# Tensor-engine instructions pinned to program order, with the deferred HGRN score work paced and paired differently

A Trainium2 kernel in Tile, reviewed for correctness before it was run.

## The reference

~~~python
import jax, jax.numpy as jnp
from jax import lax
import numpy as np
D_MODEL = 2048
BATCH = 1
SEQ = 256
DEPTH = 1
N_MIXERS = 2
N_A_LAYERS = (DEPTH + N_MIXERS - 1) // N_MIXERS
N_B_LAYERS = DEPTH // N_MIXERS
HGRN_EXPAND = 128
HGRN_HEADS = D_MODEL // HGRN_EXPAND
HGRN_KEY_DIM = HGRN_HEADS * HGRN_EXPAND
HGRN_HEAD_V = D_MODEL // HGRN_HEADS
CHUNK = 64
CONV_WIDTH = 3
FFN_DIM = 5632
EPS = 1e-6
kernel_name = "bidir_hgrn2_shortconv_convffn_hybrid"
def rmsnorm(x, w):
    x32 = x.astype(jnp.float32)
    y = x32 * lax.rsqrt(jnp.mean(x32 * x32, axis=-1, keepdims=True) + EPS)
    return (y * w.astype(jnp.float32)).astype(x.dtype)
def dwconv3(z, w):
    L = z.shape[1]
    zp = jnp.pad(z, ((0, 0), (1, 1), (0, 0)))
    return w[0] * zp[:, :L] + w[1] * zp[:, 1:L + 1] + w[2] * zp[:, 2:]
def chunked_gated_recurrence(q, k, log_f, v):
    N, H, L, K = q.shape
    V = v.shape[-1]
    n_chunks = L // CHUNK
    def to_chunks(t):
        return t.reshape(N, H, n_chunks, CHUNK, t.shape[-1]).transpose(2, 0, 1, 3, 4)
    causal_in_chunk = jnp.tril(jnp.ones((CHUNK, CHUNK), dtype=bool))[:, :, None]
    def step(S, inp):
        qi, ki, gi, vi = inp
        b = jnp.cumsum(gi, axis=2)
        inter = jnp.einsum('nhtk,nhkv->nhtv', qi * jnp.exp(b), S)
        diff = b[:, :, :, None, :] - b[:, :, None, :, :]
        decay = jnp.exp(jnp.where(causal_in_chunk, diff, -jnp.inf))
        scores = jnp.einsum('nhtk,nhsk,nhtsk->nhts', qi, ki, decay)
        intra = jnp.einsum('nhts,nhsv->nhtv', scores, vi)
        b_last = b[:, :, -1]
        k_dec = ki * jnp.exp(b_last[:, :, None, :] - b)
        S_new = jnp.exp(b_last)[..., None] * S + jnp.einsum('nhck,nhcv->nhkv', k_dec, vi)
        return S_new, inter + intra
    S0 = jnp.zeros((N, H, K, V), jnp.float32)
    _, o = lax.scan(step, S0, (to_chunks(q), to_chunks(k), to_chunks(log_f), to_chunks(v)))
    return o.transpose(1, 2, 0, 3, 4).reshape(N, H, L, V)
def hgrn2_mixer(h, w_in, w_out, g_norm_w, lb_fwd, lb_bwd):
    B_, L, _ = h.shape
    K, D = HGRN_KEY_DIM, D_MODEL
    u = h @ w_in
    q, f_f, f_b, v, g = jnp.split(u, [K, 2 * K, 3 * K, 3 * K + D], axis=-1)
    q = jax.nn.silu(q)
    def gates(f_raw, lb):
        f = lb + (1.0 - lb) * jax.nn.sigmoid(f_raw.astype(jnp.float32))
        return 1.0 - f, jnp.log(f)
    k_f, lf_f = gates(f_f, lb_fwd)
    k_b, lf_b = gates(f_b, lb_bwd)
    def heads(t, d):
        return t.reshape(t.shape[0], L, HGRN_HEADS, d).transpose(0, 2, 1, 3).astype(jnp.float32)
    rev = lambda t: t[:, ::-1]
    qs = heads(jnp.concatenate([q, rev(q)], axis=0), HGRN_EXPAND)
    ks = heads(jnp.concatenate([k_f, rev(k_b)], axis=0), HGRN_EXPAND)
    ls = heads(jnp.concatenate([lf_f, rev(lf_b)], axis=0), HGRN_EXPAND)
    vs = heads(jnp.concatenate([v, rev(v)], axis=0), HGRN_HEAD_V)
    o = chunked_gated_recurrence(qs, ks, ls, vs)
    o = o[:B_] + o[B_:, :, ::-1]
    o = o.transpose(0, 2, 1, 3)
    gh = g.reshape(B_, L, HGRN_HEADS, HGRN_HEAD_V)
    o = rmsnorm(o, g_norm_w) * jax.nn.silu(gh.astype(jnp.float32))
    return o.reshape(B_, L, D).astype(h.dtype) @ w_out
def short_conv_mixer(h, w_in, w_conv, w_out):
    u = h @ w_in
    gate_b, gate_c, x_in = jnp.split(u, 3, axis=-1)
    z = dwconv3(gate_c * x_in, w_conv)
    return (gate_b * z) @ w_out
def conv_ffn(h, w_in, w_conv, w_out):
    up = dwconv3(h @ w_in, w_conv)
    gate, val = jnp.split(up, 2, axis=-1)
    return (jax.nn.silu(gate) * val) @ w_out
def setup_inputs(seed: int = 0) -> dict:
    key = jax.random.key(seed)
    ks = jax.random.split(key, 16)
    D, K, F = D_MODEL, HGRN_KEY_DIM, FFN_DIM
    nrm = lambda k, shape, scale: jax.random.normal(k, shape, jnp.float32) * scale
    return {
        "x": nrm(ks[0], (BATCH, SEQ, D), 1.0),
        "hgrn_w_in": nrm(ks[1], (N_A_LAYERS, D, 3 * K + 2 * D), D ** -0.5),
        "hgrn_w_out": nrm(ks[2], (N_A_LAYERS, D, D), D ** -0.5),
        "hgrn_gnorm": 1.0 + nrm(ks[3], (N_A_LAYERS, HGRN_HEAD_V), 0.02),
        "hgrn_lower_bounds": nrm(ks[4], (2, N_A_LAYERS, K), 1.0),
        "sconv_w_in": nrm(ks[5], (N_B_LAYERS, D, 3 * D), D ** -0.5),
        "sconv_w_conv": nrm(ks[6], (N_B_LAYERS, CONV_WIDTH, D), CONV_WIDTH ** -0.5),
        "sconv_w_out": nrm(ks[7], (N_B_LAYERS, D, D), D ** -0.5),
        "ffn_w_in": nrm(ks[8], (DEPTH, D, 2 * F), D ** -0.5),
        "ffn_w_conv": nrm(ks[9], (DEPTH, CONV_WIDTH, 2 * F), CONV_WIDTH ** -0.5),
        "ffn_w_out": nrm(ks[10], (DEPTH, F, D), F ** -0.5),
        "norm_pre_mix": 1.0 + nrm(ks[11], (DEPTH, D), 0.02),
        "norm_post_mix": 1.0 + nrm(ks[12], (DEPTH, D), 0.02),
        "norm_pre_ffn": 1.0 + nrm(ks[13], (DEPTH, D), 0.02),
        "norm_post_ffn": 1.0 + nrm(ks[14], (DEPTH, D), 0.02),
    }
def reference(x, hgrn_w_in, hgrn_w_out, hgrn_gnorm, hgrn_lower_bounds,
              sconv_w_in, sconv_w_conv, sconv_w_out,
              ffn_w_in, ffn_w_conv, ffn_w_out,
              norm_pre_mix, norm_post_mix, norm_pre_ffn, norm_post_ffn):
    lb = jnp.cumsum(jax.nn.softmax(hgrn_lower_bounds.astype(jnp.float32), axis=1), axis=1)
    lb = lb - lb[:, :1]
    for i in range(DEPTH):
        j = i // N_MIXERS
        h = rmsnorm(x, norm_pre_mix[i])
        if i % N_MIXERS == 0:
            m = hgrn2_mixer(h, hgrn_w_in[j], hgrn_w_out[j], hgrn_gnorm[j], lb[0, j], lb[1, j])
        else:
            m = short_conv_mixer(h, sconv_w_in[j], sconv_w_conv[j], sconv_w_out[j])
        x = x + rmsnorm(m, norm_post_mix[i])
        h = rmsnorm(x, norm_pre_ffn[i])
        x = x + rmsnorm(conv_ffn(h, ffn_w_in[i], ffn_w_conv[i], ffn_w_out[i]), norm_post_ffn[i])
    return x
_drawn_inputs = setup_inputs
def setup_inputs(seed=0):
    import zlib
    import numpy as np
    out = dict(_drawn_inputs(seed))
    spreads = {}
    factors = {'hgrn_gnorm': 3.392, 'norm_post_mix': 3.532, 'norm_pre_ffn': 3.352, 'norm_post_ffn': 4.829}
    for name, (base, spread) in spreads.items():
        noise = np.random.default_rng([zlib.crc32(name.encode()), seed]).standard_normal(out[name].shape)
        drawn = base * np.exp(spread * noise) if base else spread * noise
        out[name] = __import__('jax').numpy.asarray(drawn.astype(out[name].dtype))
    for name, factor in factors.items():
        out[name] = (out[name] * factor).astype(out[name].dtype)
    return out
~~~

## The kernel before

This version passed the check below.

~~~python
from collections import deque
from contextlib import ExitStack
import numpy as np
import concourse.bass as bass
import concourse.tile as tile
from concourse import mybir
from concourse._compat import with_exitstack
from concourse.masks import make_identity
F32 = mybir.dt.float32
F32R = mybir.dt.float32r
U8 = mybir.dt.uint8
AF = mybir.ActivationFunctionType
ALU = mybir.AluOpType
AX = mybir.AxisListType
P = 128
T = 256
D = 2048
KT = D // P
NH = 16
HG = 4
NG = NH // HG
FF = 5632
FT = FF // P
NJ = FF // 512
EPS = 1e-6
NLEV = 7
LOOK = 3
WARM = 18
ORDER = [(s, g) for g in range(NG - 1) for s in "qfbgv"][:-1]
ORDER += [("q", NG - 1), ("f", NG - 1), ("b", NG - 1), ("v", NG - 2), ("g", NG - 1), ("v", NG - 1)]
C_PRE = 0
C_PREF = C_PRE + KT
C_GN = C_PREF + KT
C_LB = C_GN + 1
C_CW = C_LB + 2 * NH
C_END = C_CW + 3 * 2 * FT
@with_exitstack
def encoder_layer(
    ctx: ExitStack,
    tc: tile.TileContext,
    x: bass.AP,
    w_in: bass.AP,
    w_o: bass.AP,
    w_up: bass.AP,
    w_dn: bass.AP,
    par: bass.AP,
    post: bass.AP,
    masks: bass.AP,
    out: bass.AP,
):
    nc = tc.nc
    V, S, G = nc.vector, nc.scalar, nc.gpsimd
    def pool(stack, name, bufs=1, **kw):
        return stack.enter_context(tc.tile_pool(name=name, bufs=bufs, **kw))
    const = pool(ctx, "const")
    small = pool(ctx, "small")
    wraw = pool(ctx, "wraw", 3)
    wspl = pool(ctx, "wspl", 4)
    astack = ExitStack()
    acts = pool(astack, "acts", side="right")
    ps_g = pool(ctx, "ps_g", 6, space=bass.MemoryType.PSUM)
    ps_t = pool(ctx, "ps_t", 2, space=bass.MemoryType.PSUM)
    def stile(n, name):
        return small.tile([P, n], F32, name=name, tag=name)
    prm = const.tile([P, C_END], F32, name="prm")
    ident = const.tile([P, P], F32, name="ident")
    mneg = const.tile([P, 2 * HG], F32, name="mneg")
    r1 = const.tile([P, T], F32, name="rt", tag="rt")
    x_v = x.rearrange("(m p) d -> p m d", p=P)
    out_v = out.rearrange("(m p) d -> p m d", p=P)
    chunks = []
    chunks += [(w_in, 4 * "qfbvg".index(s) + g, 4) for s, g in ORDER]
    chunks += [(w_o, n, 4) for n in range(4)]
    C_UP = len(chunks)
    chunks += [(w_up, c, 4) for j in range(NJ) for c in (j, NJ + j)]
    chunks += [(w_dn, n, NJ) for n in range(4)]
    subs = [(ci, s) for ci, (_, _, nkg) in enumerate(chunks) for s in range(2 * nkg)]
    raws, parts = {}, {}
    at = {"prep": 0, "use": 0, "chunk": 0, "load": 0}
    soon, later, extra = deque(), deque(), []
    def step():
        if soon or later:
            (soon or later).popleft()()
    def load(pieces=1):
        ci, s = subs[at["load"]]
        wd, c, _ = chunks[ci]
        raw = wraw.tile([P, 4, 512], F32, name="raw", tag="raw")
        src = wd[c, s // 2].rearrange("p (k n) -> p k n", n=512)
        w = 4 // pieces
        raws[ci, s // 2] = raw
        at["load"] += 2
        for i in range(pieces):
            nc.sync.dma_start(raw[:, w * i : w * i + w], src[:, w * i : w * i + w])
            yield
    def prep(upto):
        while at["prep"] < min(upto, len(subs)):
            i = at["prep"]
            if at["load"] <= i:
                list(load())
            ci, s = subs[i]
            src = raws[ci, s // 2][:, 2 * (s % 2) : 2 * (s % 2) + 2, :]
            pl, sfx = (extra[0], str(s)) if ci == C_UP - 1 and s >= 2 * chunks[ci][2] - 4 else (wspl, "")
            hi = pl.tile([P, 2, 512], F32R, name="whi", tag="whi" + sfx)
            lo = pl.tile([P, 2, 512], F32R, name="wlo", tag="wlo" + sfx)
            for j in [slice(0, 1), slice(1, 2)] if i == 0 else [slice(0, 2)]:
                S.copy(hi[:, j], src[:, j])
                V.tensor_tensor(lo[:, j], src[:, j], hi[:, j].bitcast(F32), op=ALU.subtract)
            parts[ci, s] = (hi, lo)
            at["prep"] += 1
    nop = lambda: None
    def flush():
        while soon or later:
            step()
    def gemm(xx, order="plain", need=None, pre=None, mid=None):
        ci = at["chunk"]
        at["chunk"] += 1
        nsub = 2 * chunks[ci][2]
        base = subs.index((ci, 0))
        both = lambda r: [(s, m) for s in r for m in range(2)]
        each = lambda r: [(s, m) for m in range(2) for s in r]
        if order == "plain":
            seq = both(range(nsub))
        elif order == "head":
            seq = each(range(4)) + both(range(4, nsub))
        else:
            seq = both(range(nsub - 4)) + each(range(nsub - 4, nsub))
        ps = [ps_g.tile([P, 512], F32, name="pg", tag="pg") for _ in range(2)]
        for s, m in seq:
            if s == need:
                flush()
            if pre and m == 0:
                pre(s)
            if order == "head" and s < 4:
                ahead = 4 + m * s
            elif order == "tail" and s >= nsub - 4 - LOOK:
                late = s - (nsub - 4)
                ahead = nsub + (min(0, 2 * late) if late < 0 else late + 1 if m == 0 else 4)
            else:
                ahead = s + (LOOK if ci else 1)
            prep(base + ahead)
            hi, lo = parts[ci, s]
            for j in range(2):
                k = 2 * s + j
                a, b = (xx[:, k, i, m * P : (m + 1) * P] for i in range(2))
                mm = nc.tensor.matmul(ps[m], a, hi[:, j, :], start=(k == 0), stop=False)
                if j == 0 and (order == "head" and s < 4 or order == "tail" and m == 1 and s >= nsub - 4):
                    tc.keep_in_program_order(mm)
                nc.tensor.matmul(ps[m], a, lo[:, j, :], start=False, stop=False)
                nc.tensor.matmul(ps[m], b, hi[:, j, :], start=False, stop=(k == 2 * nsub - 1))
            if m == 1 or order == "head" and s < 4:
                step()
            if mid and (s, m) == (nsub - 1, 0):
                mid(ps)
        return ps
    def gemm_t(xx, need=None, pre=None):
        ci = at["chunk"]
        at["chunk"] += 1
        nsub = 2 * chunks[ci][2]
        base = subs.index((ci, 0))
        ps = [ps_g.tile([P, 2, T], F32, name="pg", tag="pg") for _ in range(4)]
        for s in range(nsub):
            if s == need:
                flush()
            if pre:
                pre(s)
            prep(base + s + (LOOK if ci else 1))
            hi, lo = parts[ci, s]
            for n in range(4):
                cs = slice(n * P, (n + 1) * P)
                for j in range(2):
                    k = 2 * s + j
                    nc.tensor.matmul(ps[n], hi[:, j, cs], xx[:, k], start=(k == 0), stop=False)
                    last = k == 2 * nsub - 1
                    nc.tensor.matmul(ps[n][:, 0, :], lo[:, j, cs], xx[:, k, 0, :], start=False, stop=last)
            step()
        return ps
    def rsqrt_mean(dst, ss, n):
        V.tensor_scalar(dst, ss, 1.0 / n, EPS, op0=ALU.mult, op1=ALU.add)
        G.tensor_tensor(dst, dst, mneg[:, : dst.shape[1]], op=ALU.pow)
    def spread(rs, name):
        tp = ps_t.tile([P, 2, T], F32, name="tp", tag="tp")
        for m in range(2):
            a = rs[:, m : m + 1].broadcast_to([P, P])
            nc.tensor.matmul(tp[:, 0, m * P : (m + 1) * P], a, ident, start=True, stop=True)
        S.copy(name, tp[:, 0, :])
    def two_tiles(dst_fn, srcs, after=None):
        def one(i):
            tp = ps_t.tile([P, 2, T], F32, name="tp", tag="tp")
            for j in range(2):
                for m in range(2):
                    c0 = (2 * i + j) * P
                    nc.tensor.transpose(tp[:, j, m * P : (m + 1) * P], srcs[m][:, c0 : c0 + P], ident)
            dst_fn(i, tp)
            if i == 1 and after:
                after()
        soon.extend([lambda: one(0), lambda: one(1)])
    xx = acts.tile([P, KT, 2, T], F32R, name="xx", tag="xx")
    hstack = ExitStack()
    sstack = ExitStack()
    spool = pool(sstack, "start", side="right")
    xs = spool.tile([P, 2, D], F32, name="xs")
    def load_x(a, b):
        nc.sync.dma_start(xs[:, :, a:b], x_v[:, :, a:b])
    nc.sync.dma_start(prm[:, :C_CW], par[:, :C_CW])
    load_x(0, 256)
    first = load(4)
    next(first), next(first)
    load_x(256, 512)
    list(first)
    load_x(512, 1024)
    list(load(2))
    load_x(1024, 1536)
    load_x(1536, 2048)
    make_identity(nc, ident)
    G.memset(mneg, -0.5)
    def load_rest():
        nc.sync.dma_start(prm[:, C_CW:], par[:, C_CW:])
    warm = ps_t.tile([P, 2, T], F32, name="tp", tag="tp")
    for i in range(WARM):
        nc.tensor.transpose(warm[:, 0, :P], ident, ident)
    lbr = prm[:, C_LB : C_LB + 2 * NH].rearrange("p (n l) -> p n l", l=1)
    lmx, lex, lsm = (spool.tile([P, 2 * NH], F32, name=n) for n in ("lmx", "lex", "lsm"))
    lb, lb1 = stile(2 * NH, "lb"), stile(2 * NH, "lb1")
    V.tensor_reduce(lmx, lbr, axis=AX.X, op=ALU.max)
    V.tensor_tensor(lex, lbr.rearrange("p n l -> p (n l)"), lmx, op=ALU.subtract)
    S.activation(lex, lex, AF.Exp)
    V.tensor_reduce(lsm, lex.rearrange("p (n l) -> p n l", l=1), axis=AX.X, op=ALU.add)
    V.reciprocal(lsm, lsm)
    V.tensor_tensor(lex, lex, lsm, op=ALU.mult)
    V.tensor_tensor(lb, lex, lex, op=ALU.subtract)
    V.tensor_scalar(lb1, lb, -1.0, 1.0, op0=ALU.mult, op1=ALU.add)
    def split_x(k2):
        tp = ps_t.tile([P, 2, T], F32, name="tp", tag="tp")
        for j in range(2):
            k = 2 * k2 + j
            for m in range(2):
                nc.tensor.transpose(tp[:, j, m * P : (m + 1) * P], xs[:, m, k * P : (k + 1) * P], ident)
        for j in range(2):
            k = 2 * k2 + j
            w1 = prm[:, C_PRE + k : C_PRE + k + 1]
            S.activation(xx[:, k, 0, :], tp[:, j, :], AF.Copy, scale=w1)
        for j in range(2):
            k = 2 * k2 + j
            w1 = prm[:, C_PRE + k : C_PRE + k + 1]
            V.scalar_tensor_tensor(
                xx[:, k, 1, :], tp[:, j, :], w1, xx[:, k, 0, :].bitcast(F32), op0=ALU.mult, op1=ALU.subtract
            )
    ss1, rs1 = stile(8, "ss1"), stile(2, "rs1")
    def square_x(q):
        for m in range(2):
            jk = spool.tile([P, 512], F32, name="jk", tag="jk", bufs=2)
            i = 4 * m + q
            c = slice(q * 512, (q + 1) * 512)
            tc.keep_in_program_order(S.activation(jk, xs[:, m, c], AF.Square, accum_out=ss1[:, i : i + 1]))
    def mean_x():
        sx = stile(2, "sx")
        V.tensor_reduce(sx, ss1.rearrange("p (m q) -> p m q", q=4), axis=AX.X, op=ALU.add)
        rsqrt_mean(rs1, sx, D)
        soon.extend([nop, lambda: spread(rs1, r1)])
    split_x(0)
    split_x(1)
    ps0 = gemm_t(xx, pre=lambda s: split_x(s + 2) if 2 * s + 4 < KT else None)
    soon.extend([lambda q=q: square_x(q) for q in range(4)] + [mean_x])
    ps1 = gemm_t(xx)
    load_rest()
    sstack.close()
    opool = pool(hstack, "oacts", side="right")
    oo = opool.tile([P, KT, 2, T], F32R, name="oo")
    mk = opool.tile([P, NLEV - 1, P], U8, name="mk")
    nc.sync.dma_start(mk, masks.rearrange("p (l t) -> p l t", t=P))
    rstack = ExitStack()
    hp = pool(rstack, "hgrn")
    nat = pool(rstack, "nat", 2)
    nsub_h = 2 * HG
    def silu_nat(ps, m, dst):
        sg = nat.tile([P, 512], F32, name="sg", tag="sg")
        S.activation(sg, ps[m], AF.Sigmoid, scale=rs1[:, m : m + 1])
        V.scalar_tensor_tensor(dst, ps[m], rs1[:, m : m + 1], sg, op0=ALU.mult, op1=ALU.mult)
    st = {}
    def each_token(ps, dst, r):
        for i, p in enumerate(ps):
            z = dst[:, i, :]
            S.copy(z, p[:, 1, :])
            V.tensor_tensor(z, p[:, 0, :], z, op=ALU.add)
        V.tensor_tensor(dst, dst, r[:, None, :].broadcast_to([P, len(ps), T]), op=ALU.mult)
    def do_q(g):
        ps = gemm_t(xx) if g else ps0
        qT = hp.tile([P, HG, T], F32, name="qT", tag="qT")
        each_token(ps, qT, r1)
        sg = nat.tile([P, HG, T], F32, name="qn", tag="qn")
        S.activation(sg, qT, AF.Sigmoid)
        V.tensor_tensor(qT, qT, sg, op=ALU.mult)
        st["q", g] = qT
    def do_f(g, d):
        ps = gemm_t(xx) if g or d else ps1
        sn = nat.tile([P, HG, T], F32, name="qn", tag="qn")
        each_token(ps, sn, r1)
        S.activation(sn, sn, AF.Sigmoid)
        if d == 0:
            flush()
            st["f", g] = hp.tile([P, 2, HG, T], F32, name="f", tag="f")
            st["k", g] = hp.tile([P, 2, HG, T], F32, name="ks", tag="ks")
            st["d", g] = hp.tile([P, 2, HG, T], F32, name="qs", tag="qs")
        f, kk, qq = st["f", g][:, d], st["k", g][:, d], st["d", g][:, 1 - d]
        def put():
            for h in range(HG):
                c = d * NH + g * HG + h
                V.tensor_scalar(
                    f[:, h, :], sn[:, h, :], lb1[:, c : c + 1], lb[:, c : c + 1], op0=ALU.mult, op1=ALU.add
                )
        def rest():
            V.tensor_scalar(kk, f, -1.0, 1.0, op0=ALU.mult, op1=ALU.add)
            V.tensor_tensor(qq, st["q", g], f, op=ALU.mult)
        soon.extend([put, rest])
    def cut(t, off, dims):
        return bass.AP(t.tensor, t.offset + off, [list(t.ap[0])] + dims)
    def halves(t, m, c0=0, n=HG * T):
        return cut(t, c0, [[2 * m, n // (2 * m)], [HG * T + m, 2], [1, m]])
    def do_scores(g):
        q, ks, qs = st["q", g], st["k", g], st["d", g]
        Sd = hp.tile([P, nsub_h, P], F32, name="Sd", tag="Sd", bufs=2)
        So = [hp.tile([P, HG, P], F32, name="So", tag=f"So{d}", bufs=2) for d in range(2)]
        st["S", g] = (Sd, So)
        bp = [st["f", g]]
        kc = [None]
        def diag(i):
            if i == 0:
                kc[0] = hp.tile([P, HG, T], F32, name="kc", tag="kc")
                V.tensor_tensor(kc[0], ks[:, 0], ks[:, 1], op=ALU.add)
            sc = ps_t.tile([P, HG, P], F32, name="sc", tag="tp")
            for j in range(HG):
                h, b = (HG * i + j) // 2, (HG * i + j) % 2
                sl = slice(b * P, (b + 1) * P)
                nc.tensor.matmul(sc[:, j, :], kc[0][:, h, sl], q[:, h, sl], start=True, stop=True)
            V.tensor_tensor(
                Sd[:, HG * i : HG * i + HG, :], sc, ident[:, None, :].broadcast_to([P, HG, P]), op=ALU.mult
            )
            if i == 1:
                gather(1)
        def gather(m):
            kc[0] = hp.tile([P, HG, T], F32, name="kc", tag="kc")
            S.copy(kc[0].rearrange("p h (n two m) -> p (h n) two m", two=2, m=m), halves(ks, m))
        def level(lev):
            m = 1 << lev
            scs = []
            for i in range(2):
                sc = ps_t.tile([P, HG, P], F32, name="sc", tag="tp")
                for j in range(HG):
                    h, b = (HG * i + j) // 2, (HG * i + j) % 2
                    sl = slice(b * P, (b + 1) * P)
                    r = halves(qs, m, h * T + b * P, P)
                    nc.tensor.matmul(sc[:, j, :], kc[0][:, h, sl], r, start=True, stop=True)
                scs.append(sc)
            w = HG * T // m
            act = lambda t: cut(t, 0, [[HG * T + m, 2], [2 * m, w // 2], [1, m]])
            V.tensor_tensor(act(ks), act(ks), cut(bp[0], 1, [[w - 1, 2], [2, w // 2], [0, m]]), op=ALU.mult)
            if lev < NLEV - 1:
                gather(2 * m)
            V.tensor_tensor(act(qs), act(qs), cut(bp[0], w + 1, [[-(w + 1), 2], [2, w // 2], [0, m]]), op=ALU.mult)
            if lev < NLEV - 1:
                nbp = hp.tile([P, 2, w // 2], F32, name="bp", tag=f"bp{lev}")
                bv = cut(bp[0], 0, [[2, w], [1, 2]])
                V.tensor_tensor(nbp.rearrange("p d n -> p (d n)"), bv[:, :, 0], bv[:, :, 1], op=ALU.mult)
                bp[0] = nbp
            for i, sc in enumerate(scs):
                sd = Sd[:, HG * i : HG * i + HG, :]
                if lev == NLEV - 1:
                    S.copy(sd[:m, :, m:], sc[:m, :, m:])
                    S.copy(sd[m:, :, :m], sc[m:, :, :m])
                else:
                    V.copy_predicated(sd, mk[:, lev, None, :].broadcast_to([P, HG, P]), sc)
        def across(d):
            sc = ps_t.tile([P, HG, P], F32, name="sc", tag="tp")
            s0, t0 = d * P, (1 - d) * P
            for h in range(HG):
                nc.tensor.matmul(
                    sc[:, h, :], ks[:, d, h, s0 : s0 + P], qs[:, 1 - d, h, t0 : t0 + P], start=True, stop=True
                )
            S.copy(So[d], sc)
        later.extend([lambda: diag(0), lambda: diag(1)])
        later.extend([lambda lev=lev: level(lev) for lev in range(NLEV)])
        later.extend([lambda: across(0), lambda: across(1)])
    def do_g(g):
        ps = gemm(xx)
        sg = [nat.tile([P, 512], F32, name="gg", tag=f"gg{m}", bufs=1) for m in range(2)]
        for m in range(2):
            silu_nat(ps, m, sg[m])
        st["g", g] = sg
    def do_v(g):
        ps = gemm(xx)
        v = hp.tile([P, 2, 512], F32, name="v", tag="v")
        for m in range(2):
            S.activation(v[:, m, :], ps[m], AF.Copy, scale=rs1[:, m : m + 1])
        st["v", g] = v
    def do_o(g):
        (Sd, So), v, sg = st["S", g], st["v", g], st["g", g]
        og = []
        def one(b):
            o = ps_t.tile([P, HG, P], F32, name="sc", tag="tp")
            for h in range(HG):
                cs = slice(h * P, (h + 1) * P)
                nc.tensor.matmul(o[:, h, :], Sd[:, 2 * h + b, :], v[:, b, cs], start=True, stop=False)
                nc.tensor.matmul(o[:, h, :], So[1 - b][:, h, :], v[:, 1 - b, cs], start=False, stop=True)
            sso = small.tile([P, HG], F32, name="sso", tag="sso", bufs=2)
            sq = nat.tile([P, 512], F32, name="sg", tag="sg")
            for h in range(HG):
                S.activation(sq[:, h * P : (h + 1) * P], o[:, h, :], AF.Square, accum_out=sso[:, h : h + 1])
            ro = small.tile([P, HG], F32, name="ro", tag="ro", bufs=2)
            rsqrt_mean(ro, sso, P)
            t = nat.tile([P, 512], F32, name="og", tag="og")
            for h in range(HG):
                cs = slice(h * P, (h + 1) * P)
                V.scalar_tensor_tensor(t[:, cs], o[:, h, :], ro[:, h : h + 1], sg[b][:, cs], op0=ALU.mult, op1=ALU.mult)
            og.append(t)
        gn = prm[:, C_GN : C_GN + 1]
        def put(i, tp):
            sl = slice(g * HG + 2 * i, g * HG + 2 * i + 2)
            S.activation(oo[:, sl, 0, :], tp, AF.Copy, scale=gn)
            V.scalar_tensor_tensor(
                oo[:, sl, 1, :], tp, gn, oo[:, sl, 0, :].bitcast(F32), op0=ALU.mult, op1=ALU.subtract
            )
        soon.extend([lambda: one(0), lambda: one(1)])
        two_tiles(put, og)
    for part, g in ORDER:
        if part == "q":
            do_q(g)
        elif part == "f":
            do_f(g, 0)
        elif part == "b":
            do_f(g, 1)
            do_scores(g)
        elif part == "g":
            do_g(g)
        else:
            do_v(g)
            do_o(g)
    ps0 = gemm(oo, need=6)
    rstack.close()
    xpool = pool(ctx, "xpool")
    x2 = xpool.tile([P, 2, D], F32, name="x2")
    bstack = ExitStack()
    bpool = pool(bstack, "bpool", side="right")
    wp = bpool.tile([P, D], F32, name="wp")
    mw = bpool.tile([P, 2, D], F32, name="mw")
    nc.sync.dma_start(wp, post[0:1, :].broadcast_to([P, D]))
    nc.sync.dma_start(x2, x_v)
    def project(xx_, sfx, ps0, wp, mw, jp, done):
        ss = stile(8, "ss" + sfx)
        part = stile(2, "part" + sfx)
        rs = stile(2, "rs" + sfx)
        def take(n, m, ps):
            cs = slice(n * 512, (n + 1) * 512)
            jk = jp.tile([P, 512], F32, name="jk", tag="jk", bufs=2)
            i = 4 * m + n
            S.activation(jk, ps[m], AF.Square, accum_out=ss[:, i : i + 1])
            if n == 3:
                r = rs[:, m : m + 1]
                V.tensor_scalar(r, ss[:, i : i + 1], 1.0 / D, part[:, m : m + 1], op0=ALU.mult, op1=ALU.add)
                G.tensor_tensor(r, r, mneg[:, :1], op=ALU.pow)
            V.tensor_tensor(mw[:, m, cs], ps[m], wp[:, cs], op=ALU.mult)
            if n == 3:
                done(m, r)
        for n in range(4):
            if n < 3:
                ps = ps0 if n == 0 else gemm(xx_)
                take(n, 0, ps)
            else:
                V.tensor_reduce(part, ss.rearrange("p (m q) -> p m q", q=4)[:, :, :3], axis=AX.X, op=ALU.add)
                V.tensor_scalar(part, part, 1.0 / D, EPS, op0=ALU.mult, op1=ALU.add)
                ps = gemm(xx_, "tail", mid=lambda ps: take(3, 0, ps))
            take(n, 1, ps)
    hh = acts.tile([P, KT, 2, T], F32R, name="hh", tag="xx")
    ss2, sx2, rs2 = stile(8, "ss2"), stile(2, "sx2"), stile(2, "rs2")
    def mix_done(m, rs):
        ms = slice(m * P, (m + 1) * P)
        def add(n):
            cs = slice(n * 512, (n + 1) * 512)
            V.scalar_tensor_tensor(x2[:, m, cs], mw[:, m, cs], rs, x2[:, m, cs], op0=ALU.mult, op1=ALU.add)
        def split(n):
            if n < 3:
                add(n + 1)
            tp = ps_t.tile([P, 4, P], F32, name="tp", tag="tp")
            for j in range(4):
                nc.tensor.transpose(tp[:, j, :], x2[:, m, n * 512 + j * P : n * 512 + (j + 1) * P], ident)
            for j in range(4):
                k = 4 * n + j
                w1 = prm[:, C_PREF + k : C_PREF + k + 1]
                S.activation(hh[:, k, 0, ms], tp[:, j, :], AF.Copy, scale=w1)
            for j in range(4):
                k = 4 * n + j
                w1 = prm[:, C_PREF + k : C_PREF + k + 1]
                V.scalar_tensor_tensor(
                    hh[:, k, 1, ms], tp[:, j, :], w1, hh[:, k, 0, ms].bitcast(F32), op0=ALU.mult, op1=ALU.subtract
                )
        def square(n):
            jk = bpool.tile([P, 512], F32, name="jk", tag="jk", bufs=2)
            i = 4 * m + n
            c = slice(n * 512, (n + 1) * 512)
            tc.keep_in_program_order(S.activation(jk, x2[:, m, c], AF.Square, accum_out=ss2[:, i : i + 1]))
        sp[m] = [lambda n=n: split(n) for n in range(4)]
        sq[m] = [lambda n=n: square(n) for n in range(4)]
        add(0)
        if m == 0:
            soon.extend([nop] + sp[0][:2] + [nop])
        else:
            soon.extend([nop, sp[1][0], sp[1][1], sp[0][2], sp[1][2], sp[0][3], sp[1][3]])
            soon.extend([lambda n=n: (sq[0][n](), sq[1][n]()) for n in range(4)])
    sp, sq = {}, {}
    extra.append(bpool)
    project(oo, "m", ps0, wp, mw, bpool, mix_done)
    ps0 = gemm(hh, "head")
    flush()
    V.tensor_reduce(sx2, ss2.rearrange("p (m q) -> p m q", q=4), axis=AX.X, op=ALU.add)
    rsqrt_mean(rs2, sx2, D)
    r2 = const.tile([P, T], F32, name="rt", tag="rt")
    spread(rs2, r2)
    bstack.close()
    hstack.close()
    gpool = pool(ctx, "gpool")
    gg = gpool.tile([P, FT, 2, T], F32R, name="gg")
    cstack = ExitStack()
    cp = pool(cstack, "cp")
    fn = pool(cstack, "fn", 2)
    def up(c, done):
        ps = gemm_t(hh) if c else ps0
        acc = cp.tile([P, 4, T], F32, name="acc", tag="acc", bufs=2)
        def put(i, tp):
            for j in range(2):
                ct = 4 * c + 2 * i + j
                cw = [prm[:, C_CW + 3 * ct + r : C_CW + 3 * ct + r + 1] for r in range(3)]
                a, z = acc[:, 2 * i + j, :], tp[:, j, :]
                S.activation(a, z, AF.Copy, scale=cw[1])
            for j in range(2):
                ct = 4 * c + 2 * i + j
                cw = [prm[:, C_CW + 3 * ct + r : C_CW + 3 * ct + r + 1] for r in range(3)]
                a, z = acc[:, 2 * i + j, :], tp[:, j, :]
                V.scalar_tensor_tensor(a[:, 1:T], z[:, 0 : T - 1], cw[0], a[:, 1:T], op0=ALU.mult, op1=ALU.add)
                V.scalar_tensor_tensor(a[:, 0 : T - 1], z[:, 1:T], cw[2], a[:, 0 : T - 1], op0=ALU.mult, op1=ALU.add)
        if c == 0:
            un = [fn.tile([P, 512], F32, name="un", tag="un") for _ in range(2)]
            for m in range(2):
                S.activation(un[m], ps[m], AF.Copy, scale=rs2[:, m : m + 1])
            two_tiles(put, un, lambda: done(acc))
            return
        z = [fn.tile([P, 2, T], F32, name="un", tag="un") for _ in range(2)]
        for i in range(2):
            each_token(ps[2 * i : 2 * i + 2], z[i], r2)
        soon.extend([lambda: put(0, z[0]), lambda: put(1, z[1]), lambda: done(acc)])
    for j in range(NJ):
        gate = []
        def gate_done(a, gate=gate):
            S.activation(a, a, AF.Silu)
            gate.append(a)
        def val_done(a, gate=gate, j=j):
            sl = slice(4 * j, 4 * j + 4)
            V.tensor_tensor(a, gate[0], a, op=ALU.mult)
            S.copy(gg[:, sl, 0, :], a)
            V.tensor_tensor(gg[:, sl, 1, :], a, gg[:, sl, 0, :].bitcast(F32), op=ALU.subtract)
        up(j, gate_done)
        up(NJ + j, val_done)
    ps0 = gemm(gg, need=20)
    cstack.close()
    astack.close()
    dpool = pool(ctx, "dpool")
    wp2 = dpool.tile([P, D], F32, name="wp2")
    fw = dpool.tile([P, 2, D], F32, name="fw")
    nc.sync.dma_start(wp2, post[1:2, :].broadcast_to([P, D]))
    def ffn_done(m, rs):
        for n in range(4):
            cs = slice(n * 512, (n + 1) * 512)
            V.scalar_tensor_tensor(fw[:, m, cs], fw[:, m, cs], rs, x2[:, m, cs], op0=ALU.mult, op1=ALU.add)
            nc.sync.dma_start(out_v[:, m, cs], fw[:, m, cs])
    project(gg, "f", ps0, wp2, fw, dpool, ffn_done)
def _masks():
    s, t = np.arange(P)[:, None], np.arange(P)[None, :]
    m = [1 << lev for lev in range(NLEV - 1)]
    mk = np.stack([(s // (2 * i) == t // (2 * i)) & (s // i != t // i) for i in m], axis=1)
    return mk.astype(np.uint8).reshape(P, -1)
def _lay(inputs):
    f = lambda n: np.asarray(inputs[n])
    w_in, w_o = f("hgrn_w_in")[0], f("hgrn_w_out")[0]
    w_up, w_dn = f("ffn_w_in")[0], f("ffn_w_out")[0]
    def tiles(w):
        k, n = w.shape
        w = w.reshape(k // 512, 4, P, n // 512, 512).transpose(3, 0, 2, 1, 4)
        return np.ascontiguousarray(w).reshape(n // 512, k // 512, P, 4 * 512)
    cw = f("ffn_w_conv")[0].reshape(3, 2 * FT, P).transpose(2, 1, 0).reshape(P, -1)
    lbd = f("hgrn_lower_bounds")[:, 0].reshape(2, NH, P).transpose(2, 0, 1).reshape(P, -1)
    par = np.concatenate(
        [
            f("norm_pre_mix")[0].reshape(KT, P).T,
            f("norm_pre_ffn")[0].reshape(KT, P).T,
            f("hgrn_gnorm")[0][:, None],
            lbd,
            cw,
        ],
        axis=1,
    )
    post = np.concatenate([f("norm_post_mix"), f("norm_post_ffn")], axis=0)
    c = np.ascontiguousarray
    return {
        "x": c(f("x")[0]),
        "w_in": tiles(w_in),
        "w_o": tiles(w_o),
        "w_up": tiles(w_up),
        "w_dn": tiles(w_dn),
        "par": c(par),
        "post": c(post),
        "masks": _masks(),
    }
def kernel(**inputs):
    import concourse.bacc as bacc
    from concourse.bass_utils import run_bass_kernel_spmd
    nc = bacc.Bacc("TRN2", target_bir_lowering=False, num_devices=1)
    arrays, args = {}, []
    for name, a in _lay(inputs).items():
        arrays[f"in_{name}"] = a
        args.append(nc.dram_tensor(f"in_{name}", a.shape, mybir.dt.from_np(a.dtype), kind="ExternalInput").ap())
    args.append(nc.dram_tensor("out_0", (T, D), F32, kind="ExternalOutput").ap())
    with tile.TileContext(nc, schedule_with_timeline_sim=True) as tc:
        encoder_layer(tc, *args)
    r = run_bass_kernel_spmd(nc, [arrays], core_ids=[0])
    return r.results[0]["out_0"].reshape(1, T, D)
~~~

## The change

The change routes every matmul and transpose through two helpers, `mm` and `tr`, that mark the instruction with `tc.keep_in_program_order`, so the tensor engine runs exactly the sequence the code writes. Because the scheduler can no longer slide score matmuls into gaps, the background score work is spaced by hand. The two diagonal tiles run together and the two cross-block tiles run together. A `nop` step precedes each stage, so the vector and scalar engines get a whole GEMM sub-step to finish before the tensor engine needs their results.

~~~diff
--- before.py
+++ after.py
@@ -107,8 +107,12 @@
                 V.tensor_tensor(lo[:, j], src[:, j], hi[:, j].bitcast(F32), op=ALU.subtract)
             parts[ci, s] = (hi, lo)
             at["prep"] += 1
     nop = lambda: None
+    def mm(out, a, b, **kw):
+        return tc.keep_in_program_order(nc.tensor.matmul(out, a, b, **kw))
+    def tr(out, a):
+        return tc.keep_in_program_order(nc.tensor.transpose(out, a, ident))
     def flush():
         while soon or later:
             step()
     def gemm(xx, order="plain", need=None, pre=None, mid=None):
@@ -141,13 +145,11 @@
             hi, lo = parts[ci, s]
             for j in range(2):
                 k = 2 * s + j
                 a, b = (xx[:, k, i, m * P : (m + 1) * P] for i in range(2))
-                mm = nc.tensor.matmul(ps[m], a, hi[:, j, :], start=(k == 0), stop=False)
-                if j == 0 and (order == "head" and s < 4 or order == "tail" and m == 1 and s >= nsub - 4):
-                    tc.keep_in_program_order(mm)
-                nc.tensor.matmul(ps[m], a, lo[:, j, :], start=False, stop=False)
-                nc.tensor.matmul(ps[m], b, hi[:, j, :], start=False, stop=(k == 2 * nsub - 1))
+                mm(ps[m], a, hi[:, j, :], start=(k == 0), stop=False)
+                mm(ps[m], a, lo[:, j, :], start=False, stop=False)
+                mm(ps[m], b, hi[:, j, :], start=False, stop=(k == 2 * nsub - 1))
             if m == 1 or order == "head" and s < 4:
                 step()
             if mid and (s, m) == (nsub - 1, 0):
                 mid(ps)
@@ -168,11 +170,11 @@
             for n in range(4):
                 cs = slice(n * P, (n + 1) * P)
                 for j in range(2):
                     k = 2 * s + j
-                    nc.tensor.matmul(ps[n], hi[:, j, cs], xx[:, k], start=(k == 0), stop=False)
+                    mm(ps[n], hi[:, j, cs], xx[:, k], start=(k == 0), stop=False)
                     last = k == 2 * nsub - 1
-                    nc.tensor.matmul(ps[n][:, 0, :], lo[:, j, cs], xx[:, k, 0, :], start=False, stop=last)
+                    mm(ps[n][:, 0, :], lo[:, j, cs], xx[:, k, 0, :], start=False, stop=last)
             step()
         return ps
     def rsqrt_mean(dst, ss, n):
         V.tensor_scalar(dst, ss, 1.0 / n, EPS, op0=ALU.mult, op1=ALU.add)
@@ -180,17 +182,17 @@
     def spread(rs, name):
         tp = ps_t.tile([P, 2, T], F32, name="tp", tag="tp")
         for m in range(2):
             a = rs[:, m : m + 1].broadcast_to([P, P])
-            nc.tensor.matmul(tp[:, 0, m * P : (m + 1) * P], a, ident, start=True, stop=True)
+            mm(tp[:, 0, m * P : (m + 1) * P], a, ident, start=True, stop=True)
         S.copy(name, tp[:, 0, :])
     def two_tiles(dst_fn, srcs, after=None):
         def one(i):
             tp = ps_t.tile([P, 2, T], F32, name="tp", tag="tp")
             for j in range(2):
                 for m in range(2):
                     c0 = (2 * i + j) * P
-                    nc.tensor.transpose(tp[:, j, m * P : (m + 1) * P], srcs[m][:, c0 : c0 + P], ident)
+                    tr(tp[:, j, m * P : (m + 1) * P], srcs[m][:, c0 : c0 + P])
             dst_fn(i, tp)
             if i == 1 and after:
                 after()
         soon.extend([lambda: one(0), lambda: one(1)])
@@ -216,9 +218,9 @@
     def load_rest():
         nc.sync.dma_start(prm[:, C_CW:], par[:, C_CW:])
     warm = ps_t.tile([P, 2, T], F32, name="tp", tag="tp")
     for i in range(WARM):
-        nc.tensor.transpose(warm[:, 0, :P], ident, ident)
+        tr(warm[:, 0, :P], ident)
     lbr = prm[:, C_LB : C_LB + 2 * NH].rearrange("p (n l) -> p n l", l=1)
     lmx, lex, lsm = (spool.tile([P, 2 * NH], F32, name=n) for n in ("lmx", "lex", "lsm"))
     lb, lb1 = stile(2 * NH, "lb"), stile(2 * NH, "lb1")
     V.tensor_reduce(lmx, lbr, axis=AX.X, op=ALU.max)
@@ -233,9 +235,9 @@
         tp = ps_t.tile([P, 2, T], F32, name="tp", tag="tp")
         for j in range(2):
             k = 2 * k2 + j
             for m in range(2):
-                nc.tensor.transpose(tp[:, j, m * P : (m + 1) * P], xs[:, m, k * P : (k + 1) * P], ident)
+                tr(tp[:, j, m * P : (m + 1) * P], xs[:, m, k * P : (k + 1) * P])
         for j in range(2):
             k = 2 * k2 + j
             w1 = prm[:, C_PRE + k : C_PRE + k + 1]
             S.activation(xx[:, k, 0, :], tp[:, j, :], AF.Copy, scale=w1)
@@ -330,9 +332,9 @@
             sc = ps_t.tile([P, HG, P], F32, name="sc", tag="tp")
             for j in range(HG):
                 h, b = (HG * i + j) // 2, (HG * i + j) % 2
                 sl = slice(b * P, (b + 1) * P)
-                nc.tensor.matmul(sc[:, j, :], kc[0][:, h, sl], q[:, h, sl], start=True, stop=True)
+                mm(sc[:, j, :], kc[0][:, h, sl], q[:, h, sl], start=True, stop=True)
             V.tensor_tensor(
                 Sd[:, HG * i : HG * i + HG, :], sc, ident[:, None, :].broadcast_to([P, HG, P]), op=ALU.mult
             )
             if i == 1:
@@ -348,9 +350,9 @@
                 for j in range(HG):
                     h, b = (HG * i + j) // 2, (HG * i + j) % 2
                     sl = slice(b * P, (b + 1) * P)
                     r = halves(qs, m, h * T + b * P, P)
-                    nc.tensor.matmul(sc[:, j, :], kc[0][:, h, sl], r, start=True, stop=True)
+                    mm(sc[:, j, :], kc[0][:, h, sl], r, start=True, stop=True)
                 scs.append(sc)
             w = HG * T // m
             act = lambda t: cut(t, 0, [[HG * T + m, 2], [2 * m, w // 2], [1, m]])
             V.tensor_tensor(act(ks), act(ks), cut(bp[0], 1, [[w - 1, 2], [2, w // 2], [0, m]]), op=ALU.mult)
@@ -372,15 +374,16 @@
         def across(d):
             sc = ps_t.tile([P, HG, P], F32, name="sc", tag="tp")
             s0, t0 = d * P, (1 - d) * P
             for h in range(HG):
-                nc.tensor.matmul(
+                mm(
                     sc[:, h, :], ks[:, d, h, s0 : s0 + P], qs[:, 1 - d, h, t0 : t0 + P], start=True, stop=True
                 )
             S.copy(So[d], sc)
-        later.extend([lambda: diag(0), lambda: diag(1)])
-        later.extend([lambda lev=lev: level(lev) for lev in range(NLEV)])
-        later.extend([lambda: across(0), lambda: across(1)])
+        later.extend([nop, lambda: (diag(0), diag(1))])
+        for lev in range(NLEV):
+            later.extend([nop, lambda lev=lev: level(lev)])
+        later.extend([nop, lambda: (across(0), across(1))])
     def do_g(g):
         ps = gemm(xx)
         sg = [nat.tile([P, 512], F32, name="gg", tag=f"gg{m}", bufs=1) for m in range(2)]
         for m in range(2):
@@ -398,10 +401,10 @@
         def one(b):
             o = ps_t.tile([P, HG, P], F32, name="sc", tag="tp")
             for h in range(HG):
                 cs = slice(h * P, (h + 1) * P)
-                nc.tensor.matmul(o[:, h, :], Sd[:, 2 * h + b, :], v[:, b, cs], start=True, stop=False)
-                nc.tensor.matmul(o[:, h, :], So[1 - b][:, h, :], v[:, 1 - b, cs], start=False, stop=True)
+                mm(o[:, h, :], Sd[:, 2 * h + b, :], v[:, b, cs], start=True, stop=False)
+                mm(o[:, h, :], So[1 - b][:, h, :], v[:, 1 - b, cs], start=False, stop=True)
             sso = small.tile([P, HG], F32, name="sso", tag="sso", bufs=2)
             sq = nat.tile([P, 512], F32, name="sg", tag="sg")
             for h in range(HG):
                 S.activation(sq[:, h * P : (h + 1) * P], o[:, h, :], AF.Square, accum_out=sso[:, h : h + 1])
@@ -480,9 +483,9 @@
             if n < 3:
                 add(n + 1)
             tp = ps_t.tile([P, 4, P], F32, name="tp", tag="tp")
             for j in range(4):
-                nc.tensor.transpose(tp[:, j, :], x2[:, m, n * 512 + j * P : n * 512 + (j + 1) * P], ident)
+                tr(tp[:, j, :], x2[:, m, n * 512 + j * P : n * 512 + (j + 1) * P])
             for j in range(4):
                 k = 4 * n + j
                 w1 = prm[:, C_PREF + k : C_PREF + k + 1]
                 S.activation(hh[:, k, 0, ms], tp[:, j, :], AF.Copy, scale=w1)
~~~

## The check

The check is the build for the chip, then a run in the instruction-level simulator with its race detector on. The run must end, and the outputs must be finite and agree with the reference within bounds. The ways it can end:

A. it passes
B. a data race: two accesses to the same memory (SBUF, PSUM or DRAM) that nothing orders, a PSUM bank conflict among them
C. a semaphore race: a wait that different increments can meet, or an increment or clear that is not ordered with a wait and can change what the wait sees
D. deadlock or hang: instructions wait on each other for ever, whether the build finds the cycle, the simulator stops, or the run times out
E. NaN or inf turns up in an output or on the way
F. wrong values: finite, but they differ from the reference by more than the check allows
G. a read of memory that was never written or still holds another tile's data, or an access out of bounds
H. the build refuses the kernel: no space, an operand or instruction that the hardware rules do not allow, or a check of the builder such as low-precision accumulation
I. the chip stops the program with an error

## The review, before the run

**Pinned tensor-engine order.** The pin can only hurt if a pool's demand, taken in program order, waits on later tensor-engine work.
- `ps_g` has 6 slots. `ps0` and `ps1` are four tiles each, both written before `do_q(0)`. `ps1[2]` waits for `ps0[0]`, which `each_token` frees with `S.copy` and one vector add. Neither needs later tensor-engine work, so there is no cycle.
- `ps_t` has 2 slots. `level` takes two and reads both before it returns. The paired `diag` and `across` calls read each tile right after its four matmuls. `spread`, `split_x` and `two_tiles` hold one at a time. Safe.
- `whi`/`wlo` have 4 slots. Plain order keeps 3 live. Head order prepares sub `s+3` only after `(s-1, 1)`. In the tail of the last `w_o` chunk, the last four subs go to `extra[0]`. Safe.
- Each PSUM tile is [128, 512] fp32, one bank. Start/stop flags, operands and dtypes are unchanged, and `mm`/`tr` pass the same arguments.

**Pacing of the deferred queue (least trusted).** `step()` pops one entry: `(soon or later).popleft()`, so `soon` always goes first. `later` used to receive 2+7+2 = 11 entries per group. It now receives 2+14+2 = 18. Every HGRN GEMM has `nsub = 8`, so it gives 8 steps.

Group 0, after `do_f(0, 1)` and `do_scores(0)`: `soon = [put, rest]` and `later` holds 18.
- `do_g(0)`, 8 steps: put, rest, nop, diag, nop, L0, nop, L1. 12 remain.
- `do_v(0)`, 8 steps: nop, L2, nop, L3, nop, L4, nop, L5. 4 remain: nop, L6, nop, across.
- `do_o(0)` runs straight after `do_v(0)`, with no flush, and puts `one(0)`, `one(1)` and two transposes into `soon`.
- The first step of `do_q(1)` pops `one(0)`, ahead of L6 and `across`.

`one(0)` issues `mm(o[:, h, :], So[1 - b][:, h, :], ...)`, which reads `So[1]`. The only writer of `So` is `S.copy(So[d], sc)` in `across`, still in the queue. The tile was created in `do_scores` and has never been written. `Sd` is also short of L6, the two 64-wide off-diagonal quadrants.

Dependencies follow traced order, so the later copy becomes a write after a read; nothing makes the read wait for it. The only `flush()` on this path is in `do_f(1, 0)`, after all eight steps of `do_q(1)` have emitted the four output entries and then L6 and `across`.

The old count was safe: 2 + 11 = 13 entries against 16 steps.

Other groups:
- Group 1 repeats the fault, with 20 entries against 16 steps.
- Group 2 is safe. `do_o(2)` comes after `q3`, `f3` and its flush.
- Group 3 fits exactly. `v2` takes put, rest and 6; `g3` takes 4 output entries and 4; `v3` takes the last 8.

**Failure form.** A tile gets its slot at its first write, so this read has no slot behind it. The likely report is a read of an unwritten tile. If the read gets an address anyway, `hp` lies in SBUF that nothing wrote before, so it yields NaN through `o`, the norm and `oo`. A builder that made the read wait for a slot would find a cycle with the later write.

**Other checks.** The `xs`/`oo` overlap, the mask load, the conv boundary slices, the two `project` tails and the head ordering of `hh` are unchanged, and their program order is valid. The ordered `Square` activations do not block the `ps0` evacuation. No semaphore is hand-written.

Chances: A 3%, B 1%, C 1%, D 10%, E 16%, F 3%, G 62%, H 3%, I 1%.

Forecast: G.

## The result

The version read memory that it had not written, or went out of bounds.

~~~text
RuntimeError: Attempt to read data for sbuf tensor So_818 (id: 104) accessed memory that's uninitialized
~~~

## The repair

A later version passed the same check. Against the failing version:

~~~diff
--- before.py
+++ after.py
@@ -185,7 +185,7 @@
             a = rs[:, m : m + 1].broadcast_to([P, P])
             mm(tp[:, 0, m * P : (m + 1) * P], a, ident, start=True, stop=True)
         S.copy(name, tp[:, 0, :])
-    def two_tiles(dst_fn, srcs, after=None):
+    def two_tiles(dst_fn, srcs, queue, after=None):
         def one(i):
             tp = ps_t.tile([P, 2, T], F32, name="tp", tag="tp")
             for j in range(2):
@@ -195,7 +195,7 @@
             dst_fn(i, tp)
             if i == 1 and after:
                 after()
-        soon.extend([lambda: one(0), lambda: one(1)])
+        queue.extend([lambda: one(0), lambda: one(1)])
     xx = acts.tile([P, KT, 2, T], F32R, name="xx", tag="xx")
     hstack = ExitStack()
     sstack = ExitStack()
@@ -422,8 +422,9 @@
             V.scalar_tensor_tensor(
                 oo[:, sl, 1, :], tp, gn, oo[:, sl, 0, :].bitcast(F32), op0=ALU.mult, op1=ALU.subtract
             )
-        soon.extend([lambda: one(0), lambda: one(1)])
-        two_tiles(put, og)
+        queue = soon if g == NG - 2 else later
+        queue.extend([nop, lambda: one(0), lambda: one(1), nop])
+        two_tiles(put, og, queue)
     for part, g in ORDER:
         if part == "q":
             do_q(g)
@@ -543,7 +544,7 @@
             un = [fn.tile([P, 512], F32, name="un", tag="un") for _ in range(2)]
             for m in range(2):
                 S.activation(un[m], ps[m], AF.Copy, scale=rs2[:, m : m + 1])
-            two_tiles(put, un, lambda: done(acc))
+            two_tiles(put, un, soon, lambda: done(acc))
             return
         z = [fn.tile([P, 2, T], F32, name="un", tag="un") for _ in range(2)]
         for i in range(2):
~~~

## Which parts matter

Each of these was run through the same check:

- only the part of the repair at lines 425 to 426 (from `soon.extend([lambda: one(0), lambda: one(1)])`) of the failing version: was refused by the build ("IndexError: list index out of range /   line 177, in gemm_t: step() /   line 83, in step: (soon or later).popleft()()")
- the repair without its part at lines 198 to 198 (from `soon.extend([lambda: one(0), lambda: one(1)])`) of the failing version: was refused by the build ("IndexError: list index out of range /   line 177, in gemm_t: step() /   line 83, in step: (soon or later).popleft()()")

## Why

**The fault.** `do_scores` now puts a `nop` in front of every stage: `later.extend([nop, lambda: (diag(0), diag(1))])`, then `later.extend([nop, lambda lev=lev: level(lev)])` for seven levels, then `later.extend([nop, lambda: (across(0), across(1))])`. That is 2 + 14 + 2 = 18 entries, where there were 2 + 7 + 2 = 11. The places that drain the queue did not change. `step()` pops one entry with `(soon or later).popleft()()`, and each HGRN GEMM calls it 8 times.

For group 0, `do_f(0, 1)` leaves `put` and `rest` in `soon`, and `do_scores(0)` fills `later`.
- `do_g(0)`, 8 steps: put, rest, nop, diag, nop, L0, nop, L1.
- `do_v(0)`, 8 steps: nop, L2, nop, L3, nop, L4, nop, L5.
- Still queued: nop, L6, nop, across.

So 20 entries met 16 steps. Before the change, 13 met 16, and `later` was empty when `do_o` ran.

`do_o(0)` follows at once with `soon.extend([lambda: one(0), lambda: one(1)])`. `soon` goes first, so the first step of `do_q(1)` traces `one(0)`. Its second matmul reads `So[1 - b][:, h, :]`, which is `So[1]` for b = 0. The only writer, `S.copy(So[d], sc)` in `across`, is traced later in the same GEMM. Dependencies follow traced order, so nothing makes the read wait for that copy. The tool reports exactly such a read: "sbuf tensor So_818 (id: 104) accessed memory that's uninitialized". Both `So` tiles carry that name, so the message alone does not say which one or which group; the code puts group 0's `So[1]` first.

**A second fault behind it.** `one(0)` also reads `Sd` before L6. The diagonal product has already written zeros there, so an uninitialised-memory check would not see that part.

**The cure.** `queue = soon if g == NG - 2 else later` puts the output work in the queue that holds its producers, so first-in, first-out order places `one` behind L6 and `across`. In group 0, `do_q(1)` now pops nop, L6, nop, across, nop, one(0), one(1), nop. `do_f(1, 0)` takes the two transposes. Group 1 is alike. In group 3, nop and `across` remain after `do_v(3)`. The `oo` GEMM pops six entries in sub-steps 0 to 5, and `need=6` flushes the transposes before that group's columns are used. The read now follows its write, so this is a real cure.

Group 2 keeps `soon`. Its scores are already drained by the end of `do_f(3, 0)`, and `later` holds group 3's stages when `do_o(2)` runs. In `later`, its output would be traced after `do_g(3)` writes group 3's single-buffered `gg` tiles (not run).

`queue.extend(...)` in `two_tiles` is a necessary companion. Both partial runs left the transposes in `soon` while `one` sat in `later`. `srcs`, the list `og`, was then still empty, which fits the `IndexError` raised from `step()`.

The new parameter and the conv call `two_tiles(put, un, soon, ...)` only carry the argument; the conv path behaves as before. The added `nop` entries around `one` are pacing and do not supply the order; the repair without them was not run. The `mm`/`tr` pins stay in the passing version, and the read is traced before its write with or without them.

**Not settled:** the repair without its `nop` entries, and the failing version with only its stage `nop`s removed.

## On a chip

Yes, by the code: the output matmuls would use `So` before `across` fills it and `Sd` before L6, and no dependency would delay them, so the mixer output would be wrong without any error from this cause. What unwritten SBUF holds on a chip is not shown, but the missing L6 quadrants alone give wrong sums.

## The review in hindsight

The review was right, in cause and in letter. The deciding step was counting both sides of the queue: "It now receives 2+14+2 = 18", set against 8 steps per GEMM. That left "4 remain: nop, L6, nop, across" when `do_o(0)` queued its work. It then used the priority in `(soon or later)` to see `one(0)` overtake `across`, and named `So[1]` and its only writer.

It also repeated the count for the other groups. Group 2 being drained by the end of `do_f(3, 0)` is the same distinction the repair draws with `g == NG - 2`.

Its paragraph on the failure form left open whether the read would be refused for lack of a slot, return NaN or end in a cycle. The run settled this: it ended at a read reported as uninitialised, not with a NaN or a cycle.

## What to carry to other kernels

When a change adds entries, even empty ones, to a queue of deferred work, recount entries against pops up to the first consumer, for every trip. A consumer put in the higher-priority queue overtakes any producer still waiting in the lower one, so check that each of its producers has already been popped, by a step or by a flush. Move every dependent stage together: with `one` moved and its transposes left behind, the transposes ran first and the build failed.
